# A change to a kernel

A Trainium2 kernel in Tile. Each change is traced through the code before it is run; then its result is given, and at the end why.

## The inputs

From the reference program:

~~~python
D_MODEL = 1024
BATCH = 1
SEQ = 512
DEPTH = 1
GRID_W = 64
CTX_LEN = 256
HEAD_DIM = 64
A_HEADS = 4
A_KV_HEADS = 2
A_WIDTH = A_HEADS * HEAD_DIM
A_KV_WIDTH = A_KV_HEADS * HEAD_DIM
HY_WIDTH = 256
HY_ORDER = 2
HY_IN = (HY_ORDER + 1) * HY_WIDTH
HY_BANDS = 16
HY_EMB_DIM = 1 + 2 * HY_BANDS
HY_HIDDEN = 64
HY_FILTER_CH = 2 * HY_ORDER * HY_WIDTH
HY_FAST_DECAY = 0.3
HY_SLOW_DECAY = 1.5
HY_TARGET = 1e-2
D_HEADS = 4
D_VALUE_DIM = 2 * HEAD_DIM
D_WIDTH = D_HEADS * D_VALUE_DIM
D_QK_WIDTH = D_HEADS * 2 * HEAD_DIM
MIX_WIDTH = A_WIDTH + HY_WIDTH + D_WIDTH
IN_SPLITS = (A_WIDTH, A_WIDTH + A_KV_WIDTH, A_WIDTH + 2 * A_KV_WIDTH, A_WIDTH + 2 * A_KV_WIDTH + HY_IN, A_WIDTH + 2 * A_KV_WIDTH + HY_IN + D_QK_WIDTH, A_WIDTH + 2 * A_KV_WIDTH + HY_IN + 2 * D_QK_WIDTH)
IN_WIDTH = A_WIDTH + 2 * A_KV_WIDTH + HY_IN + 2 * D_QK_WIDTH + D_WIDTH
D_FF = 2816
ROPE_THETA = 10000.0
Q_BLOCK = 128
EPS = 1e-6
kernel_name = 'hybrid_parallel_heads_flow_block'
~~~

The reference program's inputs, by name, type and shape:

~~~text
x: float32 [1, 512, 1024]
c: float32 [1, 1024]
ctx: float32 [1, 256, 1024]
c_ctx: float32 [1024]
norm1_g: float32 [1, 1024]
norm2_g: float32 [1, 1024]
w_mod: float32 [1, 1024, 6144]
b_mod: float32 [1, 6144]
w_in: float32 [1, 1024, 2816]
qn_a: float32 [1, 64]
kn_a: float32 [1, 64]
qn_d: float32 [1, 64]
kn_d: float32 [1, 64]
lam_q1: float32 [1, 64]
lam_k1: float32 [1, 64]
lam_q2: float32 [1, 64]
lam_k2: float32 [1, 64]
hy_conv_w: float32 [1, 3, 768]
hy_conv_b: float32 [1, 768]
hy_fw1: float32 [1, 33, 64]
hy_fb1: float32 [1, 64]
hy_fw2: float32 [1, 64, 64]
hy_fb2: float32 [1, 64]
hy_fw3: float32 [1, 64, 1024]
hy_fb3: float32 [1, 1024]
hy_freq: float32 [1, 64]
hy_bias: float32 [1, 2, 256]
g_out: float32 [1, 1024]
w_out: float32 [1, 1024, 1024]
w_up: float32 [1, 1024, 5632]
ffn_conv_w: float32 [1, 3, 2816]
ffn_conv_b: float32 [1, 2816]
w_down: float32 [1, 2816, 1024]
~~~

## The kernel

This version passes the check below. Parts that the changes do not touch are left out, as marked.

~~~python
import math
import numpy as np
import concourse.bass as bass
import concourse.tile as tile
from concourse import mybir
F32 = mybir.dt.float32
F32R = mybir.dt.float32r
AF = mybir.ActivationFunctionType
ALU = mybir.AluOpType
AX = mybir.AxisListType
PSUM = bass.MemoryType.PSUM
NOSYNC = mybir.DependencyInfo(mybir.DependencyClass.NoSync, mybir.DependencyReason.DATA)
P = 128
# ... lines 14 to 22 stand in the diff
D = 1024
T = 512
TC = 256
NK = D // P
# ... lines 27 to 33 left out
def block_kernel(tc, x, ctxt, small, ffs, wmod1, wmod2, whyd, wqkvd, woutd, wupd, wdownd,
                 fw1d, fw2d, fw3d, hbiasd, gains, identd, zTd, decayd, dftd, coefd, roped, out):
    nc = tc.nc
    V, S, G, T_ = nc.vector, nc.scalar, nc.gpsimd, nc.tensor
    dma = nc.sync.dma_start
    def pool(name, bufs=1, side="left", space=None):
# ... lines 40 to 49 left out
    def close(p):
        p_close.pop(id(p)).__exit__(None, None, None)
    def f(ap):
        return ap.bitcast(F32)
    def hi_of(dst, src, eng):
        if eng == "a":
            return S.copy(dst, src)
        elif eng == "v":
            V.tensor_copy(dst, src)
        else:
            G.tensor_scalar(dst, src, 1.0, 0.0, ALU.mult, ALU.add)
    def lo_of(dst, src, hi, eng):
        e = V if eng == "v" else G
        return e.tensor_tensor(dst, src, f(hi), ALU.subtract)
    def mm3(o, ah, al, bh, bl, start, stop):
        i0 = T_.matmul(o, ah, bh, start=start, stop=False)
        T_.matmul(o, ah, bl, start=False, stop=False)
        return i0, T_.matmul(o, al, bh, start=False, stop=stop)
    class Bank:
        def __init__(self, tile_):
            self.t, self.last = tile_, None
        def mm3(self, o, ah, al, bh, bl, stop):
            i0, i1 = mm3(o, ah, al, bh, bl, self.last is None, stop)
            if self.last is not None:
                tc.add_manual_dep(i0.ins, self.last.ins.name, NOSYNC, reason="order in the bank")
            self.last = i1
    cst = pool("cst")
    wp = pool("wp")
    tmp = pool("tmp")
    raw1 = pool("raw1")
    qk = pool("qk", side="right")
    dfp = pool("dfp", side="right")
    psB = pool("psB", space=PSUM)
    def pa(name):
        return psB.tile([P, 512], F32, tag="a", bufs=3, name=name)
# ... lines 85 to 91 stand in the diff
        def __init__(self, pl, units, heng, leng, rb=3, hb=2, tag="w", rpl=None):
            self.pl, self.units, self.heng, self.leng = pl, units, heng, leng
            self.rb, self.hb, self.tag = rb, hb, tag
            self.rpl, self.rtag = (rpl, "wr") if rpl is not None else (pl, tag + "r")
            self.raw, self.split = {}, {}
        def load(self, i):
            if i < len(self.units) and i not in self.raw:
                r = self.rpl.tile([P, 1024], F32, tag=self.rtag, bufs=self.rb, name=f"{self.tag}r{i}")
                dma(r, self.units[i])
                self.raw[i] = r
        def prep(self, i):
            if i < len(self.units) and i not in self.split:
                self.load(i)
                r = self.raw[i]
                h = self.pl.tile([P, 1024], F32R, tag=self.tag + "h", bufs=self.hb, name=f"{self.tag}h{i}")
                l = self.pl.tile([P, 1024], F32R, tag=self.tag + "l", bufs=self.hb, name=f"{self.tag}l{i}")
# ... lines 108 to 120 left out
    dma(smA, small)
    ident = cst.tile([P, P], F32, name="ident")
    dma(ident, identd)
    zT = fil1.tile([33, T], F32, name="zT")
    dma(zT, zTd)
    fw1 = fil1.tile([33, 64], F32, name="fw1")
    dma(fw1, fw1d)
    mraw = {}
    def mod1_load(*units):
        for i in units:
            mraw[i] = raw1.tile([P, 2048], F32, tag="r", bufs=4, name=f"mraw{i}")
            ins = dma(mraw[i], wmod1[i])
# ... lines 133 to 135 left out
    for h_ in range(2):
        dma(fw2[64 * h_:64 * h_ + 64], fw2d)
    fw3 = fil1.tile([65, 1024], F32, name="fw3")
    dma(fw3, fw3d)
# ... lines 140 to 143 left out
    dma(decay, decayd.rearrange("(a p) c -> p a c", p=P))
    mod1_load(1)
    hbias = fil.tile([1, 512], F32, name="hbias")
    dma(hbias, hbiasd)
    mod1_load(2)
    ones = cst.tile([P, P], F32, name="ones")
    V.memset(ones, 1.0)
    epsc = cst.tile([P, 1], F32, name="epsc")
    V.memset(epsc, EPS)
    mhalf = cst.tile([P, 64], F32, name="mhalf")
    V.memset(mhalf, -0.5)
    def rstd_of(o, ss, n, k):
        G.tensor_scalar(o, ss, 1.0 / n, EPS, ALU.mult, ALU.add)
        G.tensor_tensor(o, o, mhalf[:, :k], ALU.pow)
    cols = cst.tile([P, NCOL], F32, name="cols")
    t0 = pt("smAT")
    T_.transpose(t0[:, :NCOL], smA, ident[:NCOL, :NCOL])
    V.tensor_copy(cols, t0[:, :NCOL])
    sv = cst.tile([P, 16], F32, name="sv")
    S.activation(sv, cols[:, C_C:C_C + 16], AF.Silu)
    scol = fil.tile([P, 8, 32], F32, name="scol")
    G.memset(scol, 0.0)
# ... lines 166 to 173 left out
    def ftmp(name):
        return fil.tile([P, 512], F32, tag="tmp", bufs=8, name=name)
    def sin_layer(dst, ps, bcol, name):
        ar, kk = ftmp(name + "a")[:, :256], ftmp(name + "k")[:, :256]
        V.tensor_scalar(ar, ps, cols[:, bcol:bcol + 1], cols[:, C_FREQ:C_FREQ + 1], ALU.add, ALU.mult)
        V.tensor_scalar(kk, ar, 1.0 / TWO_PI, MAGIC, ALU.mult, ALU.add)
        V.tensor_scalar(kk, kk, -MAGIC, None, ALU.add)
        for cw in (CW1, CW2, CW3):
            V.scalar_tensor_tensor(ar, kk, -cw, ar, ALU.mult, ALU.add)
        ins = V.tensor_scalar(ar, ar, PI_LO, -PI_LO, ALU.min, ALU.max)
# ... lines 184 to 190 stand in the diff
    def mod1_columns():
        t0 = pt("modT")
        for i in range(4):
            T_.transpose(t0[:, i * P:(i + 1) * P], msb[:, i * P:(i + 1) * P], ident)
        return t0.rearrange("p (i j m) -> p i j m", i=4, j=4)[:, :, :, 0:2]
    dft = {}
    names = ("ce", "se", "co", "so", "ceT", "seT")
    def load_dft(g):
        if g < 2:
            stage = qk.tile([P, 4, 256], F32, tag=("yhn", "qa")[g], bufs=1, name=f"dft_{g}").rearrange("p a c -> p (a c)")
        else:
            stage = wp.tile([P, 1024], F32, tag="wr", bufs=3, name=f"dft_{g}")
        st = stage.rearrange("p (m a f) -> p m a f", m=2, a=2)
        dma(st, dftd[2 * g:2 * g + 2].rearrange("m (a p) f -> p m a f", p=P))
        h = dfp.tile([P, 2, 2, 256], F32R, name=f"dfh{g}")
        l = dfp.tile([P, 2, 2, 256], F32R, name=f"dfl{g}")
        hi_of(h, st, "a")
        lo_of(l, st, h, "p")
        for j in range(2):
            dft[names[2 * g + j]] = (h[:, j], l[:, j])
    ss = cst.tile([P, 6], F32, name="ss1")
    sx = cst.tile([P, 2, 6], F32, name="sx1")
    rs = cst.tile([P, 6], F32, name="rs1")
    xn = {}
    def x_load(a):
        xn[a] = big(f"xo{a}")
        dma(xn[a], x[a * P:(a + 1) * P, :] if a < 4 else ctxt[(a - 4) * P:(a - 3) * P, :])
    def normalise(a):
# ... lines 219 to 221 left out
        for j in range(2):
            junk = ftmp(f"xs{a}{j}") if a < 4 else hm_of(f"xs{a}{j}")
            S.activation(junk, xo[:, j * 512:(j + 1) * 512], AF.Square, accum_out=sx[:, j, a:a + 1])
        G.tensor_tensor(ss[:, a:a + 1], sx[:, 0, a:a + 1], sx[:, 1, a:a + 1], ALU.add)
        rstd_of(rs[:, a:a + 1], ss[:, a:a + 1], D, 1)
        G.tensor_scalar(xo, xo, rs[:, a:a + 1], 0.0, ALU.mult, ALU.add)
# ... lines 228 to 233 left out
    def fold_of(kind, i):
        src = sd[:, :, "sd".index(kind)]
        for nm, op, e in (("p", ALU.add, V), ("m", ALU.subtract, G if i else V)):
            o = ftmp(f"fp{kind}{nm}{i}")
            e.tensor_tensor(o, src[:, i], src[:, i + 2], op)
            h = fop.tile([P, 512], F32R, tag=f"fh{nm}{i}", bufs=1, name=f"fh{kind}{nm}{i}")
# ... lines 240 to 243 left out
    def transform(o, mat, m, src, parts=(1, 0)):
        mh, ml = dft[mat]
# ... lines 246 to 249 left out
    def spectrum(kind, mt, parts=(1, 0)):
# ... lines 251 to 259 left out
        if kind == "s":
# ... lines 261 to 263 left out
        for dst, cc, cs_ in todo:
            S.activation(dst, oc, AF.Copy, scale=coef[:, mt, cc:cc + 1])
            V.scalar_tensor_tensor(dst, os_, coef[:, mt, cs_:cs_ + 1], dst, ALU.mult, ALU.add)
    def transposed(grp, dh, dl, v, hm_tile):
        n = len(grp) * P
        for k in range(NK):
            t0 = pt(f"xT{v}{k}")
            for j, a in enumerate(grp):
                T_.transpose(t0[:, j * P:(j + 1) * P], xn[a][:, k * P:(k + 1) * P], ident)
            hm = hm_tile(f"hm{v}{k}")
            if k % 2:
                last[2] = V.tensor_scalar(hm[:, :n], t0[:, :n], gs1[:, v, k:k + 1], modc[:, k, v:v + 1], ALU.mult, ALU.add)
            else:
                S.activation(hm[:, :n], t0[:, :n], AF.Identity, scale=gs1[:, v, k:k + 1], bias=modc[:, k, v:v + 1])
            last[3] = hi_of(dh[:, k], hm[:, :n], "a")
            last[4 + k % 2] = lo_of(dl[:, k], hm[:, :n], dh[:, k], "p" if k % 2 else "v")
            yield
    order = tc.manual_schedule(engines={mybir.EngineType.PE})
    order.__enter__()
    lower, upper = slice(0, 64), slice(64, P)
    t0 = pa("f1")
    for h_, sl in ((0, lower), (1, upper)):
        T_.matmul(t0[sl, :256], fw1, zT[:, h_ * 256:(h_ + 1) * 256], start=True, stop=True)
# ... lines 287 to 289 left out
    h2 = fil1.tile([65, T], F32, name="h2")
    V.memset(h2[64:65], 1.0)
    t0 = pa("f2")
    for sl in (lower, upper):
        T_.matmul(t0[sl, :256], fw2[sl], h1[sl], start=True, stop=True)
# ... lines 295 to 300 left out
    dma(coef, coefd.rearrange("(m p) c -> p m c", p=P))
    mod1_load(4)
    for a in (2, 3):
        x_load(a)
    mod1_load(5)
    load_dft(1)
# ... lines 307 to 313 stand in the diff
            t0 = pa(f"f3_{a}{d}")
            T_.matmul(t0, h2[:, a * P:(a + 1) * P], fw3s[:, d], start=True, stop=True)
            V.tensor_tensor(sd[:, a, d].rearrange("p (o c) -> p o c", o=2), t0.rearrange("p (o c) -> p o c", o=2),
                            decay[:, a:a + 1, :].broadcast_to([P, 2, 256]), ALU.mult)
        habs = [ftmp(f"habs{a}{d}") for d in range(2)]
        for d in range(2):
            S.activation(habs[d], sd[:, a, d], AF.Abs)
# ... lines 321 to 323 left out
    def filter_norm(n):
        T_.matmul(l1, ones, hsum[aorder[n]], start=n == 0, stop=n == 3)
# ... lines 326 to 338 left out
    close(fil1)
# ... lines 340 to 344 left out
    V.scalar_tensor_tensor(hbias, l1[0:1], EPS, hbias, ALU.add, ALU.mult)
# ... lines 346 to 349 left out
    S.activation(nrm, l1, AF.Identity, bias=epsc)
# ... lines 351 to 361 left out
    S.copy(msb, mps)
# ... lines 363 to 366 left out
    modc = cst.tile([P, 16, 2], F32, name="modc")
# ... lines 368 to 394 left out
    yhn = qk.tile([P, 4, 256], F32, tag="yhn", bufs=1, name="yhn")
# ... lines 396 to 398 left out
    shy = Stream(wp, [whyd[i] for i in range(6)], lambda i: "a", lambda i: "v")
    with tc.issue_after(last[0].ins), tc.issue_after(loaded.ins):
        shy.get(0)
    for u in range(6):
# ... lines 403 to 410 left out
        ut = hyp.tile([P, T], F32, tag="ut", bufs=2, name=f"ut{u}")
        wc = lambda j: cols[:, C_HW + 6 * j + u:C_HW + 6 * j + u + 1]
        S.activation(ut, o, AF.Identity, bias=cols[:, C_HB + u:C_HB + u + 1], scale=wc(1))
        V.scalar_tensor_tensor(ut[:, 1:], o[:, :-1], wc(0), ut[:, 1:], ALU.mult, ALU.add)
        V.scalar_tensor_tensor(ut[:, :-1], o[:, 1:], wc(2), ut[:, :-1], ALU.mult, ALU.add)
        fo = hyp.tile([P, T], F32, tag="fo", bufs=1, name=f"ufo{u}")
# ... lines 417 to 423 left out
        t0 = pt(f"hyT{u}")
        for j in range(4):
            T_.transpose(t0[:, j * P:(j + 1) * P], fo[:, j * P:(j + 1) * P], ident)
# ... lines 427 to 434 left out
    with tc.issue_after(hT_end[0].ins), tc.issue_after(hT_end[1].ins):
        for a in (4, 5):
            normalise(a)
    for _ in transposed((4, 5), cTh, cTl, 1, hm_of):
# ... lines 439 to 445 stand in the diff
            cm, co_, sm, so_ = (("ce", 0, "se", 2), ("co", 2, "so", 0))[par]
            transform(vv[:, :256], cm, m, lambda i: (pmh[:, co_ + i], pml[:, co_ + i]))
            transform(vv[:, 256:], sm, m, lambda i: (pmh[:, so_ + i], pml[:, so_ + i]))
            v2 = vv.rearrange("p (w c) -> p w c", w=2)
            a1 = A14[:, 0:2, oc] if mt == 0 else A14[:, mt + 1:mt + 2, oc].broadcast_to([P, 2, 256])
            t1 = hyp.tile([P, 2, 256], F32, tag="t1", bufs=2, name=f"t1{order}{mt}")
            t2 = hyp.tile([P, 2, 256], F32, tag="t2", bufs=2, name=f"t2{order}{mt}")
# ... lines 453 to 456 left out
            yh_ = hyp.tile([P, 2, 256], F32R, tag="yh", bufs=2, name=f"yh{order}{mt}")
            yl_ = hyp.tile([P, 2, 256], F32R, tag="yl", bufs=2, name=f"yl{order}{mt}")
            hi_of(yh_, t1, "a")
            lo_of(yl_, t1, yh_, "p")
            for w_, (dst, mat) in enumerate((("P", "ceT"), ("M", "seT")) if par == 0 else (("M", "coT"), ("P", "soT"))):
                mh, ml = dft[mat]
                for tt in range(2):
                    sl = slice(tt * P, (tt + 1) * P)
                    PM[dst].mm3(PM[dst].t[:, tt * 256:(tt + 1) * 256], mh[:, m, sl], ml[:, m, sl],
                                yh_[:, w_], yl_[:, w_], mt == 3 and tt == 1)
        ms = hyp.tile([P, 512], F32, tag="t1", bufs=2, name=f"ms{order}")
        S.copy(ms, PM["M"].t)
        r = yhn if order else xg[0]
        fl = lambda t, a: t[:, a:a + 2].rearrange("p a c -> p (a c)")
        for a, op, e in ((0, ALU.add, V), (2, ALU.subtract, G)):
            t = hyp.tile([P, 512], F32, tag="t2", bufs=2, name=f"pm{order}{a}")
            V.tensor_tensor(t, PM["P"].t, ms, op)
            e.tensor_tensor(fl(r, a), t, fl(xg[order], a), ALU.mult)
# ... lines 475 to 485 left out
    ssh = cst.tile([P, 4], F32, name="ssh")
    for a in range(4):
        t = hyp.tile([P, 512], F32, tag="t1", bufs=2, name=f"yhsq{a}")
        S.activation(t[:, :256], yhn[:, a], AF.Square, accum_out=ssh[:, a:a + 1])
    rsh = cst.tile([P, 4], F32, name="rsh")
    rstd_of(rsh, ssh, 256, 4)
    for a in range(4):
        G.tensor_scalar(yhn[:, a], yhn[:, a], rsh[:, a:a + 1], 0.0, ALU.mult, ALU.add)
    close(hyp)
    close(dfp)
    yp = pool("yp", side="right")
    wx = pool("wx", side="right")
    vy = pool("vy", side="right")
    qd = qk.tile([P, 4, 512], F32, tag="qd", bufs=1, name="qd")
    qa = qk.tile([P, 4, 256], F32, tag="qa", bufs=1, name="qa")
    kd = [vy.tile([P, 6, 256], F32, tag=f"kd{i}", bufs=1, name=f"kd{i}") for i in range(2)]
    ka = vy.tile([P, 6, P], F32, name="ka")
    gbc = tmp.tile([P, 4, 64], F32, name="gbc")
    for i in range(4):
        dma(gbc[:, i, :], gains[i:i + 1, :].broadcast_to([P, 64]))
    rope = tmp.tile([P, 2, 4, 64], F32, name="rope")
    dma(rope, roped.rearrange("s (a p) d -> p s a d", p=P))
    def tables(i):
        a = tmp.tile([P, 4, 64], F32, tag="cg", bufs=2, name=f"cg{i}")
        b = tmp.tile([P, 4, 64], F32, tag="sg", bufs=2, name=f"sg{i}")
        gb = gbc[:, i:i + 1, :].broadcast_to([P, 4, 64])
        with tc.issue_after(hT_end[1].ins):
            G.tensor_tensor(a, rope[:, 0], gb, ALU.mult)
            G.tensor_tensor(b, rope[:, 1], gb, ALU.mult)
        return a, b
    def y_tile(name):
# ... lines 517 to 531 stand in the diff
        lo_of(ql, t0, qh, "v")
        dma(f(qs[0:64, 0]), f(qh[0:64]))
        dma(f(qs[64:P, 0]), f(ql[0:64]))
        dma(f(qs[0:64, 1]), f(ql[64:P]))
# ... lines 536 to 564 stand in the diff
            for j in range(2):
                hr = slice(64 * j, 64 * j + 64)
# ... lines 567 to 587 stand in the diff
    lp = cst.tile([P, 4], F32, name="lp")
    V.tensor_tensor(lp[:, 0:1], cols[:, C_LAM:C_LAM + 1], cols[:, C_LAM + 1:C_LAM + 2], ALU.mult)
    V.tensor_tensor(lp[:, 1:2], cols[:, C_LAM + 2:C_LAM + 3], cols[:, C_LAM + 3:C_LAM + 4], ALU.mult)
    t0 = pt("lamps")
    T_.matmul(t0[:, :2], ones, lp[:, 0:2], start=True, stop=True)
    V.tensor_copy(lp[:, 0:2], t0[:, :2])
    V.memset(lp[:, 2:4], math.e)
    G.tensor_tensor(lp[:, 0:2], lp[:, 2:4], lp[:, 0:2], ALU.pow)
    V.tensor_tensor(nlam, lp[:, 1:2], lp[:, 0:1], ALU.subtract)
    V.tensor_scalar(nlam, nlam, -LAM_INIT, None, ALU.add)
    Vt = []
    m2 = pool("m2", side="right")
# ... lines 600 to 605 stand in the diff
        if n == m2s["end"]:
            return
        m2s["n"] = n + 1
        g, k = n // NK, n % NK
        r = m2s["pl"].tile([P, D], F32, tag="mr", bufs=2, name=f"mraw{g}{k}")
        dma(r, wmod2[g, k])
        if k == 0:
            m2s["a"] = m2s["pl"].tile([P, D], F32, tag="ma", bufs=1, name=f"macc{g}")
            V.tensor_scalar(m2s["a"], r, sv[:, 0:1], None, ALU.mult)
        else:
            V.scalar_tensor_tensor(m2s["a"], r, sv[:, k:k + 1], m2s["a"], ALU.mult, ALU.add)
        if k == NK - 1:
            def due(a=m2s["a"]):
                t0 = m2s["ps"](f"mc{g}")
# ... lines 620 to 626 stand in the diff
    corder = (0, 1, 4, 2, 3, 5, 6, 7)
    tabs = {}
    for ci, ch in enumerate(corder):
        kv = ch in (2, 3, 5, 6, 7)
# ... lines 631 to 641 stand in the diff
                th, tl = (hTh, hTl) if b < 2 else (cTh, cTl)
                for j in range(2):
                    tt = (2 * b + j) if b < 2 else j
                    sl = slice(tt * P, (tt + 1) * P)
                    for kk in range(4):
# ... lines 647 to 652 stand in the diff
            kt0 = 2 + 2 * b if lat else 0
            bv = bank.rearrange("p (j g d) -> p j g d", j=2, g=4)
            b2 = bank.rearrange("p (j c) -> p j c", j=2)
            if ch in (0, 1, 2, 3, 4, 5):
# ... lines 657 to 663 left out
                t512 = lambda nm: big(f"{nm}{ch}{b}")[:, :2 * ngr * 64].rearrange("p (j g d) -> p j g d", j=2, g=ngr)
                sq = t512("sq")
                S.activation(sq, src, AF.Square)
                s8 = tmp.tile([P, 2, ngr], F32, tag="s8", bufs=2, name=f"s8{ch}{b}")
                V.tensor_reduce(s8, sq, AX.X, ALU.add)
                r8 = tmp.tile([P, 2, ngr], F32, tag="r8", bufs=2, name=f"r8{ch}{b}")
                rstd_of(r8.rearrange("p j g -> p (j g)"), s8.rearrange("p j g -> p (j g)"), 64, 2 * ngr)
                if isq:
                    G.tensor_scalar(r8, r8, QK_SCALE, 0.0, ALU.mult, ALU.add)
                if isq:
                    dst = (qa[:, 2 * b:2 * b + 2, :] if ch == 4 else qd[:, 2 * b:2 * b + 2, ch * 256:(ch + 1) * 256])
                elif ch == 5:
                    dst = ka[:, kt0:kt0 + 2, :]
                else:
                    dst = kd[ch - 2][:, kt0:kt0 + 2, :]
                dst4 = dst.rearrange("p j (g d) -> p j g d", d=64)
                r4 = r8.rearrange("p j g -> p j g").unsqueeze(3).broadcast_to([P, 2, ngr, 64])
                if lat:
                    ra, rb = t512("ra"), t512("rb")
                    for tg, tab in zip((ra, rb), tabs[ti]):
                        tb = tab[:, 2 * b:2 * b + 2, :].unsqueeze(2).broadcast_to([P, 2, ngr, 64])
                        V.tensor_tensor(tg, src, tb, ALU.mult)
                    swp = rb.rearrange("p j g (i w) -> p (j g i) w", w=2)[:, :, ::-1]
                    ras = ra.rearrange("p j g (i w) -> p (j g i) w", w=2)
                    G.tensor_tensor(ras, ras, swp, ALU.add)
                    G.tensor_tensor(dst4, ra, r4, ALU.mult)
                else:
# ... lines 691 to 693 left out
                    G.tensor_tensor(dst4, ra, r4, ALU.mult)
            if ch == 5:
                if b == 0:
                    for i in range(2):
                        t = vy.tile([P, 6, P], F32, name=f"va{i}")
                        G.memset(t, 0.0)
                        Vt.append(t)
                for i in range(2):
                    cs = slice(128 + 64 * i, 192 + 64 * i)
                    S.copy(Vt[i][:, kt0:kt0 + 2, 64 * i:64 * i + 64], b2[:, :, cs])
            if ch >= 6:
                if b == 0:
                    Vt += [vy.tile([P, 6, P], F32, tag=f"vd{ch}{i}", bufs=1, name=f"vd{ch}{i}") for i in range(2)]
                for i in range(2):
# ... lines 708 to 716 stand in the diff
    close(tmp)
    psC = pool("psC", space=PSUM)
    att = pool("att")
    def ps_y(name):
        return psC.tile([P, 512], F32, tag="y", bufs=1, name=name)
    def ps_t(name):
# ... lines 723 to 741 stand in the diff
            t = vy.tile([P, 2, 6, P], F32R, tag=f"kd{j}", bufs=1, name=f"vas{j}")
            hi_of(t[:, 0], Vt[j], "a")
            yield
            lo_of(t[:, 1], Vt[j], t[:, 0], "p")
            va_split.append(t)
            yield
    def at_tiles(m, kind, name):
        at = att.tile([P, 6, 256], F32R if kind == "a" else F32, tag="at", bufs=3, name="at" + name)
        if kind == "d":
            return at, None
        return at, [vy.tile([P, 3, 256], F32R, tag=f"vd{6 + m % 2}{i}", bufs=1, name=f"al{i}{name}") for i in range(2)]
    def natural(name, ysb):
        t0 = ps_t("yn" + name)
        for tt in range(4):
            T_.transpose(t0[:, tt * P:(tt + 1) * P], ysb[:, tt * P:(tt + 1) * P], ident)
        return t0
    def y3(name):
        return att.tile([P, 512], F32, tag="y3", bufs=3, name=name)
    Y = [None] * 8
    def y_out(slot, name, yn, rev=False):
        t0 = ps_t("yT" + name)
        for tt in range(4):
            T_.transpose(t0[:, tt * P:(tt + 1) * P], yn(tt), ident)
        yt = y_tile(f"Y{slot}")
# ... lines 766 to 769 left out
        for sl, h, l in parts:
            S.activation(h, t0[:, sl], AF.Copy, scale=gc)
        yield
# ... lines 773 to 775 left out
        yield
    def finish_d(h, yps, rr):
        ysb = y3(f"ysbd{h}")
        S.copy(ysb, yps)
        yield
        yn0 = natural(f"d{h}", ysb)
        yn, sq = y3(f"ynd{h}"), y3(f"ysqd{h}")
        S.copy(yn, yn0)
        S.activation(sq, yn, AF.Square)
        yield
        v4 = lambda t: t.rearrange("p (a d) -> p a d", a=4)
        s4 = att.tile([P, 3, 4], F32, tag="s4", bufs=2, name=f"s4d{h}")
        V.tensor_reduce(s4[:, 0], v4(sq), AX.X, ALU.add)
        V.tensor_tensor(s4[:, 1], rr[:, :, 0], rr[:, :, 0], ALU.mult)
        V.tensor_tensor(s4[:, 0], s4[:, 0], s4[:, 1], ALU.mult)
        rstd_of(s4[:, 2], s4[:, 0], P, 4)
        yield
        yield
        V.scalar_tensor_tensor(s4[:, 2], s4[:, 2], 1.0 - LAM_INIT, rr[:, :, 0], ALU.mult, ALU.mult)
        V.tensor_tensor(v4(yn), v4(yn), s4[:, 2].unsqueeze(2).broadcast_to([P, 4, P]), ALU.mult)
        yield
        yield from y_out(4 + h, f"d{h}", lambda tt: yn[:, tt * P:(tt + 1) * P])
    sta = att.tile([P, 4, 4], F32, name="sta")
    rra = att.tile([P, 4, 4], F32, name="rra")
    sa = att.tile([P, 3, 4], F32, name="sa")
    yna = {}
    def finish_a(b, yps):
        V.reciprocal(rra[:, :, 2 * b:2 * b + 2], sta[:, :, 2 * b:2 * b + 2])
        ysb = y3(f"ysba{b}")
        S.copy(ysb, yps)
        yield
        yn0 = natural(f"a{b}", ysb)
        yield
        yn = att.tile([P, 4, 2, 64], F32, name=f"yna{b}")
        V.tensor_tensor(yn, yn0.rearrange("p (a j d) -> p a j d", a=4, j=2),
                        rra[:, :, 2 * b:2 * b + 2].unsqueeze(3).broadcast_to([P, 4, 2, 64]), ALU.mult)
        yield
        sq = y3(f"ysqa{b}").rearrange("p (a c) -> p a c", a=4)
        S.activation(sq, yn.rearrange("p a j d -> p a (j d)"), AF.Square)
        yield
        V.tensor_reduce(sa[:, b], sq, AX.X, ALU.add)
        yna[b] = yn
        if b == 1:
            V.tensor_tensor(sa[:, 0], sa[:, 0], sa[:, 1], ALU.add)
            rstd_of(sa[:, 2], sa[:, 0], 256, 4)
            yield
            yield
            for b_ in range(2):
                yv = yna[b_].rearrange("p a j d -> p a (j d)")
                V.tensor_tensor(yv, yv, sa[:, 2].unsqueeze(2).broadcast_to([P, 4, P]), ALU.mult)
                yield
                yield from y_out(b_, f"a{b_}", lambda tt: yv[:, tt])
    steps = []
    for i, (kind, h) in enumerate(jobs):
        if kind == "d":
# ... lines 831 to 837 stand in the diff
        nm = f"{kind}{h}{tt}{j}{jj}"
# ... lines 839 to 863 stand in the diff
        if tt % 2 == 0 and hh == 0:
            state["at", n // 2] = at_tiles(n // 2, kind, nm)
        at, al = state["at", n // 2]
        sl = slice((tt % 2) * P, (tt % 2 + 1) * P)
        t0 = ps_t("T" + nm)
        for i in range(3):
            T_.transpose(t0[:, i * P:(i + 1) * P], p_[:, (3 * hh + i) * P:(3 * hh + i + 1) * P], ident)
# ... lines 871 to 873 left out
        if al:
            later.append(lambda: lo_of(al[hh][:, :, sl], tv, hi, "v"))
    def values(n):
        i, kind, h, tt, j = steps[n]
        hf_ = tt // 2
        at, al = state["at", n // 2]
        if ("y", i) not in state:
            state["y", i] = ps_y(f"y{kind}{h}")
        yps = state["y", i]
        o = yps[:, hf_ * 256:(hf_ + 1) * 256]
        for kt in range(3 * (tt % 2), 3 * (tt % 2) + 3):
            if kind == "d":
                T_.matmul(o, Vt[2 + h][:, kt], at[:, kt], start=kt == 0, stop=kt == 5)
            else:
                v = va_split[j]
# ... lines 889 to 895 stand in the diff
    def start(g):
        running.append(g)
    def advance():
        for g in list(running):
            try:
                next(g)
            except StopIteration:
                running.remove(g)
    wo = {}
    po = {}
    korder = (4, 5, 6, 7, 2, 3, 0, 1)
    def wo_unit(n_):
# ... lines 908 to 920 stand in the diff
    def po_of(tt, n):
        if (tt, n) not in po:
            if n:
                po[tt, n] = (ps_y, ps_t, ps_s, ps_y)[tt](f"o{tt}{n}")[:, :512]
            else:
                o = ps_s(f"o{tt}{n}")
                po[tt, n], po[tt + 1, n] = o[:, :512], o[:, 512:]
        return po[tt, n]
    def accumulate(tt, n, i0, i1):
        sl = slice(tt * P, (tt + 1) * P)
        for i in range(i0, i1):
# ... lines 932 to 939 stand in the diff
    order.__enter__()
    while n < len(steps) + D_V:
# ... lines 942 to 948 stand in the diff
            b = HY_AT.index(n)
            start(y_out(2 + b, f"h{b}", lambda tt, b=b: yhn[:, tt, b * P:(b + 1) * P], rev=True))
        late = n >= LATE
        if late:
            if on(D_T):
                for hh in range(2):
                    transposes(n - D_T, held[n - D_T][0], hh)
                held.pop(n - D_T)
            if n - 1 in waiting:
                held[n - 1] = waiting.pop(n - 1)()
            if on(D_C):
                combine(n - D_C, held[n - D_C])
            while later:
                later.pop(0)()
# ... lines 963 to 967 left out
        else:
            held[n] = front(n, 0)()
            if on(D_C):
                combine(n - D_C, held[n - D_C])
            advance()
            if on(D_T):
                transposes(n - D_T, held[n - D_T][0], 0)
            held[n] += front(n, 1)()
            if on(D_T):
                transposes(n - D_T, held.pop(n - D_T)[0], 1)
# ... lines 978 to 983 left out
        for tt, i in fill[:cnt]:
# ... lines 985 to 987 left out
    while running:
        advance()
    for tt, i in fill:
        accumulate(tt, 0, i, i + 1)
    order.__exit__(None, None, None)
# ... lines 993 to 998 stand in the diff
    up_ = pool("up")
    dp = pool("dp")
    x1 = x1p.tile([P, 4, D], F32, name="x1")
    h2h = h2p.tile([P, NK, T], F32R, name="h2h")
    h2l = h2p.tile([P, NK, T], F32R, name="h2l")
    for n_ in range(3, 8):
        wo_unit(n_)
    for tt in range(4):
        dma(x1[:, tt], x[tt * P:(tt + 1) * P, :])
    mrow = x1p.tile([P, D], F32, name="mrow")
    def spread(i, pst):
        for n in range(2):
            t0 = pst(f"mr{i}{n}")
            for k in range(4):
                src = mcol[:, 3 * i, 4 * n + k:4 * n + k + 1].broadcast_to([P, P])
                T_.transpose(t0[:, k * P:(k + 1) * P], src, ident)
            S.copy(mrow[:, n * 512:(n + 1) * 512], t0)
    spread(0, ps_t)
    ss2 = cst.tile([P, 3, 4], F32, name="ss2")
    rs2 = cst.tile([P, 4], F32, name="rs2")
    xn2 = {}
    def project(tt, n):
        o, ns = po_of(tt, n), slice(n * 512, (n + 1) * 512)
        t = dp.tile([P, 512], F32, tag="ot", bufs=2, name=f"ot{tt}{n}")
        V.tensor_tensor(t, o, mrow[:, ns], ALU.mult)
        V.tensor_tensor(x1[:, tt, ns], x1[:, tt, ns], t, ALU.add)
        S.activation(t, x1[:, tt, ns], AF.Square, accum_out=ss2[:, n, tt:tt + 1])
        if n:
            V.tensor_tensor(ss2[:, 2, tt:tt + 1], ss2[:, 0, tt:tt + 1], ss2[:, 1, tt:tt + 1], ALU.add)
            rstd_of(rs2[:, tt:tt + 1], ss2[:, 2, tt:tt + 1], D, 1)
    def normalise(pair):
        for tt in (2 * pair, 2 * pair + 1):
            xo = dp.tile([P, D], F32, tag="xo2", bufs=2, name=f"xo2{tt}")
            S.activation(xo[:, :512], x1[:, tt, :512], AF.Copy, scale=rs2[:, tt:tt + 1])
            V.tensor_scalar(xo[:, 512:], x1[:, tt, 512:], rs2[:, tt:tt + 1], None, ALU.mult)
            xn2[tt] = xo
    def modulate2(pair, k):
        hs = slice(pair * 256, pair * 256 + 256)
        t0 = ps_t(f"xT2{pair}{k}")[:, :256]
        for j in range(2):
            T_.transpose(t0[:, j * P:(j + 1) * P], xn2[2 * pair + j][:, k * P:(k + 1) * P], ident)
        hm = dp.tile([P, 256], F32, tag="hm2", bufs=2, name=f"hm2{pair}{k}")
# ... lines 1041 to 1044 left out
    su = Stream(up_, [wupd[i] for i in range(2 * NFF)], lambda i: "a", lambda i: "p" if i < 4 else "v", rb=3, hb=HB, tag="u", rpl=wp)
# ... lines 1046 to 1050 left out
    def up(i, w_, o, sl, ks=range(NK)):
# ... lines 1052 to 1054 left out
    order = tc.manual_schedule(engines={E_.PE})
    order.__enter__()
    for tt in range(0, 4, 2):
# ... lines 1058 to 1061 left out
    for tt in range(3):
# ... lines 1063 to 1074 left out
    for pair in range(2):
        hs = slice(pair * 256, pair * 256 + 256)
        k3 = 0
        for k in range(NK):
            while k2 < min(k + UP_AHEAD, NK):
                modulate2(pair, k2)
                k2 += 1
            for i in range(2):
                ks = (k,) if i == 0 or k > UP_LAG else () if k < UP_LAG else range(UP_LAG + 1)
                for w_ in range(2):
                    up(i, w_, halves[i][w_], hs, ks)
# ... lines 1086 to 1091 left out
    order.__exit__(None, None, None)
    close(dp)
    close(wx)
    close(yp)
    close(qk)
    ep = pool("ep")
    smB = ep.tile([88, P], F32, name="smB")
    dma(smB, ffs)
    fcol = ep.tile([P, 88], F32, name="fcol")
    gT = ep.tile([P, NFF, T], F32, name="gT")
    t0 = ps_y("smBT")
    T_.transpose(t0[:, :88], smB, ident[:88, :88])
    V.tensor_copy(fcol, t0[:, :88])
    m2s["pl"], m2s["ps"], m2s["end"] = ep, ps_y, 4 * NK
    for i in range(NFF):
        if 2 <= i < 20 and i % 2 == 0:
            mod2_step()
        if i == 20:
            spread(1, ps_y)
        oa, ov = halves[i] if i < 2 else pair_of(i)
        if i >= 2:
            for w_, o in enumerate((oa, ov)):
                up(i, w_, o, slice(0, T))
        wc = lambda j: fcol[:, 22 * j + i:22 * j + i + 1]
        t = ep.tile([P, T], F32, tag="ga", bufs=2, name=f"ga{i}")
        S.activation(t, oa, AF.Identity, bias=wc(3), scale=wc(1))
        V.scalar_tensor_tensor(t[:, 1:], oa[:, :-1], wc(0), t[:, 1:], ALU.mult, ALU.add)
        V.scalar_tensor_tensor(t[:, :-1], oa[:, 1:], wc(2), t[:, :-1], ALU.mult, ALU.add)
        ge = ep.tile([P, T], F32, tag="ge", bufs=2, name=f"ge{i}")
        S.activation(ge, t, AF.Gelu_apprx_tanh)
        V.tensor_tensor(gT[:, i], ge, ov, ALU.mult)
    close(psC)
# ... lines 1124 to 1126 left out
    sd = Stream(up_, [wdownd[i] for i in range(NFF)], lambda i: "a", lambda i: "v", rb=3, hb=HB, tag="u", rpl=wp)
    gs = {}
    def gsplit(k):
        if k not in gs:
            gh = ep.tile([P, T], F32R, tag="gh", bufs=HB, name=f"gh{k}")
            gl = ep.tile([P, T], F32R, tag="gl", bufs=HB, name=f"gl{k}")
# ... lines 1133 to 1149 left out
        for tt in range(4):
# ... lines 1151 to 1155 left out
    for tt in range(4):
# ... lines 1157 to 1207 left out
def _constants():
    f4 = np.float32
    n = 512
    order = np.concatenate([np.arange(256), np.arange(511, 255, -1)])
# ... lines 1212 to 1221 left out
    tt = (2 * np.arange(256) + 1)[:, None].astype(np.float64)
# ... lines 1223 to 1225 left out
    ce, se, co, so = np.cos(ae), np.sin(ae), np.cos(ao), np.sin(ao)
# ... lines 1227 to 1238 left out
    ident = np.eye(128, dtype=f4)
    return [np.ascontiguousarray(a.astype(f4)) for a in (ident, zT, decay, dft, coef, rope)]
def kernel(**inputs):
# ... lines 1242 to 1245 left out
    for n, a in enumerate(_lay_out(inputs)):
        arrays[f"in{n}_dram"] = a
        args.append(nc.dram_tensor(f"in{n}_dram", a.shape, F32, kind="ExternalInput").ap())
# ... lines 1249 to 1253 left out
~~~

## The check

Each version is built for the chip and then run in the instruction-level simulator with its race detector on. The run must end, and the outputs must be finite and agree with the reference within bounds. A version can fail by a data race, a semaphore race, a deadlock, NaN or inf, wrong values, a read of memory that it has not written, or a refusal by the build. The simulator fills memory that was never written with NaN and refuses most reads of bytes that still belong to an earlier tile. Tile gives a tile its slot at its first write; tiles of one tag take their slots in the order in which the code first writes them, while other ready work may be reordered; a deadlock over slots is found when the kernel is built.

## Change 1, to the kernel above

~~~diff
--- before.py
+++ after.py
@@ -14,9 +14,10 @@
 WO_LO = "ppppvvvv"
 D_C, D_T, D_V = 1, 3, 5
 LATE = 16
-PREP_AT = (0, 4, 7, 12, 17)
+EARLY = 3
+PREP_AT = (4, 7, 12, 17)
 VA_AT = 13
-HY_AT = (2, 3)
+HY_AT = (5, 6)
 WO_AT = (24, 26, 28)
 TAIL = (2, 0, 0, 0, 0, 0, 7, 0, 0, 2)
 UP_AT, UP_AHEAD, UP_NEXT, UP_LAG = 4, 5, 5, 2
@@ -85,7 +86,7 @@
     def pt(name):
         return psB.tile([P, 512], F32, tag="t", bufs=3, name=name)
     def pp(name):
-        return psB.tile([P, 512], F32, tag="p", bufs=2, name=name)
+        return psB.tile([P, 1024], F32, tag="p", bufs=1, name=name)
     def big(name):
         return tmp.tile([P, 1024], F32, tag="b", bufs=4, name=name)
     class Stream:
@@ -184,7 +185,8 @@
         for o, i in dst:
             S.activation(o, ar[i], AF.Sin)
         return ins
-    mps = pp("modc")
+    modl = pp("modl")
+    mps, l1 = modl[:, :512], modl[:, 512:]
     def mod1(k):
         for j in range(4):
             T_.matmul(mps[32 * j:32 * j + 32], scol[:, k], mraw[k][:, j * 512:(j + 1) * 512], start=k == 0, stop=k == 7)
@@ -307,7 +309,6 @@
     mod1_load(6)
     loaded = mod1_load(7)
     sd = fil.tile([P, 4, 2, 512], F32, name="sd")
-    l1 = pp("l1")
     hsum = {}
     def filter_part(a):
         for d in range(2):
@@ -439,7 +440,8 @@
         pass
     def conv(order, pmh, pml):
         oc = slice(order * 256, (order + 1) * 256)
-        PM = {"P": Bank(pp(f"P{order}")), "M": Bank(pp(f"M{order}"))}
+        pm = pp(f"PM{order}")
+        PM = {"P": Bank(pm[:, :512]), "M": Bank(pm[:, 512:])}
         for mt in range(4):
             par, m = mt // 2, mt % 2
             vv = pt(f"vv{order}{mt}")
@@ -517,15 +519,40 @@
         return yp.tile([P, 2, T], F32R, tag="y", bufs=8, name=name)
     def rows_of(t, n):
         return t.rearrange("p a c -> p (a c)")[:, :n]
-    def stack_q(name, tiles, ps, early, res):
+    jobs = [("d", h) for h in range(4)] + [("a", b) for b in range(2)]
+    prepared = [{} for _ in jobs]
+    sets = {}
+    def set_of(i):
+        w = i % 2
+        if w not in sets:
+            if w:
+                q = m2.tile([P, 1024], F32R, tag="ma", bufs=1, name="qsX")
+                k = wx.tile([P, 2, 1024], F32R, tag="x", bufs=1, name="ksX")
+                z = [m2.tile([P, 1024], F32R, tag="mr", bufs=2, name=f"kzX{j}")[:, :768] for j in range(2)]
+                q, k = q.rearrange("p (a c) -> p a c", a=2), [k[:, j, :768] for j in range(2)]
+            else:
+                q = att.tile([P, 2, T], F32R, name="qsY")
+                k = att.tile([P, 2, 768], F32R, name="ksY")
+                z = att.tile([P, 2, 768], F32R, name="kzY")
+                k, z = [k[:, j] for j in range(2)], [z[:, j] for j in range(2)]
+            for j in range(2):
+                G.memset(f(z[j][64 - 64 * j:128 - 64 * j]), 0.0)
+            sets[w] = q, k, z
+        return sets[w]
+    def unstacked(i, name):
+        if i == 1:
+            return tmp.tile([P, 1024], F32R, tag="b", bufs=4, name=name)
+        return att.tile([P, 1024], F32R, tag="qk", bufs=1, name=name)
+    def stack_q(i, name, tiles, ps):
+        res = prepared[i]
         t0 = ps("qT" + name)
         for tt in range(4):
             T_.transpose(t0[:, tt * P:(tt + 1) * P], tiles(tt), ident)
-        if early:
-            qhl, qs = y_tile("qhl" + name), y_tile("qs" + name)
-        else:
-            qhl = att.tile([P, 2, T], F32R, tag="qk", bufs=1, name="qhl" + name)
-            qs = att.tile([P, 2, T], F32R, tag="qs", bufs=2, name="qs" + name)
+        if i == 0:
+            qhl, res["kh"], qs = (y_tile(n + name) for n in ("qhl", "kh", "qs"))
+        else:
+            qhl = unstacked(i, "qhl" + name).rearrange("p (a c) -> p a c", a=2)
+            qs = set_of(i)[0]
         qh, ql = qhl[:, 0], qhl[:, 1]
         hi_of(qh, t0, "a")
         yield
@@ -536,29 +563,21 @@
         dma(f(qs[64:P, 1]), f(qh[64:P]))
         res["q"] = qs
         yield
-    kzs = []
-    def stack_k(name, tiles, ps, early, res):
-        if early:
-            kh, *ks, kz0, kz1 = (rows_of(y_tile(f"{n}{name}"), 768) for n in ("kh", "ks0", "ks1", "kz0", "kz1"))
+    def stack_k(i, name, tiles, ps):
+        res = prepared[i]
+        if i == 0:
+            kh = rows_of(res.pop("kh"), 768)
+            *ks, kz0, kz1 = (rows_of(y_tile(f"{n}{name}"), 768) for n in ("ks0", "ks1", "kz0", "kz1"))
             kz = [kz0, kz1]
             for j in range(2):
                 G.memset(f(kz[j][64 - 64 * j:128 - 64 * j]), 0.0)
         else:
-            kh = att.tile([P, 768], F32R, tag="qk", bufs=1, name="kh" + name)
-            ks = att.tile([P, 2, 768], F32R, tag="ks", bufs=2, name="ks" + name)
-            ks = [ks[:, 0], ks[:, 1]]
-            if len(kzs) < 2:
-                kz = att.tile([P, 2, 768], F32R, name="kz" + name)
-                for j in range(2):
-                    G.memset(f(kz[64 - 64 * j:128 - 64 * j, j]), 0.0)
-                kzs.append([kz[:, 0], kz[:, 1]])
-            else:
-                kzs.append(kzs[-2])
-            kz = kzs[-1]
+            kh = unstacked(i, "kh" + name)[:, :768]
+            _, ks, kz = set_of(i)
         for half in range(2):
             t0 = ps(f"kT{half}" + name)
-            for i in range(3):
-                T_.transpose(t0[:, i * P:(i + 1) * P], tiles(3 * half + i), ident)
+            for n in range(3):
+                T_.transpose(t0[:, n * P:(n + 1) * P], tiles(3 * half + n), ident)
             sl = slice(half * 384, half * 384 + 384)
             hi_of(kh[:, sl], t0[:, :384], "a")
             yield
@@ -567,21 +586,19 @@
                 lo_of(kz[j][hr, sl], t0[hr, :384], kh[hr, sl], "v")
             if half:
                 for j in range(2):
-                    for half in range(2):
-                        dma(f(ks[j][64 * half:64 * half + 64]), f(kh[64 * j:64 * j + 64]))
+                    for hf_ in range(2):
+                        dma(f(ks[j][64 * hf_:64 * hf_ + 64]), f(kh[64 * j:64 * j + 64]))
                 res["k"] = ks, kz
             yield
-    jobs = [("d", h) for h in range(4)] + [("a", b) for b in range(2)]
-    prepared = [{} for _ in jobs]
-    def prepare(i, ps, early=False):
+    def prepare(i, ps):
         kind, h = jobs[i]
         if kind == "d":
-            yield from stack_q(f"d{h}", lambda tt: qd[:, tt, h * P:(h + 1) * P], ps, early, prepared[i])
-            yield from stack_k(f"d{h}", lambda kt: kd[h // 2][:, kt, (h % 2) * P:(h % 2 + 1) * P], ps, early, prepared[i])
-        else:
-            yield from stack_q(f"a{h}", lambda tt: qa[:, tt, h * P:(h + 1) * P], ps, early, prepared[i])
+            yield from stack_q(i, f"d{h}", lambda tt: qd[:, tt, h * P:(h + 1) * P], ps)
+            yield from stack_k(i, f"d{h}", lambda kt: kd[h // 2][:, kt, (h % 2) * P:(h % 2 + 1) * P], ps)
+        else:
+            yield from stack_q(i, f"a{h}", lambda tt: qa[:, tt, h * P:(h + 1) * P], ps)
             if h == 0:
-                yield from stack_k("a", lambda kt: ka[:, kt], ps, early, prepared[i])
+                yield from stack_k(i, "a", lambda kt: ka[:, kt], ps)
             else:
                 prepared[i]["k"] = prepared[i - 1]["k"]
     nlam = cst.tile([P, 1], F32, name="nlam")
@@ -600,6 +617,8 @@
     mcol = cst.tile([P, 4, 8], F32, name="mcol")
     m2s = {"n": 0, "pl": m2, "end": 3 * NK}
     def mod2_step():
+        if m2s.pop("pause", False):
+            return
         if "due" in m2s:
             m2s.pop("due")()
         n = m2s["n"]
@@ -620,7 +639,40 @@
                 for i in range(NK):
                     T_.matmul(t0[:, 2 * i:2 * i + 2], a[:, i * P:(i + 1) * P], ones[:, 0:2], start=True, stop=True)
                 V.tensor_tensor(mcol[:, g], t0[:, 0:16:2], cols[:, C_BM + 8 * g:C_BM + 8 * g + 8], ALU.add)
-            m2s["due"] = due
+            m2s["due"], m2s["pause"] = due, True
+    def scores(s, qs, ks, kz, j, tt):
+        q2 = qs[:, j, tt * P:(tt + 1) * P]
+        for c0, c1 in ((0, 512), (512, 768)):
+            T_.matmul(s[:, c0:c1], q2, ks[j][:, c0:c1], start=True, stop=False)
+            T_.matmul(s[:, c0:c1], q2, kz[j][:, c0:c1], start=False, stop=True)
+    def exp_of(p_, mx, s, stat):
+        V.tensor_reduce(mx, s[:, :768], AX.X, ALU.max, negate=True)
+        S.activation(p_, s[:, :768], AF.Exp, bias=mx, scale=1.0, accum_out=stat)
+    def mix(pj, rr, st, ml):
+        V.reciprocal(rr, st)
+        V.scalar_tensor_tensor(ml, rr[:, 1:2], nlam, st[:, 0:1], ALU.mult, ALU.mult)
+        G.tensor_scalar(pj[1], pj[1], ml, 0.0, ALU.mult, ALU.add)
+        G.tensor_tensor(pj[0], pj[0], pj[1], ALU.add)
+    held = {}
+    state = {"st0": cst.tile([P, 4, 2], F32, name="std0"), "rr0": cst.tile([P, 4, 2], F32, name="rrd0")}
+    def early_step(e):
+        n, jj = divmod(e, 2)
+        if n >= EARLY:
+            return
+        qs, (ks, kz) = prepared[0]["q"], prepared[0]["k"]
+        s = pp(f"se{n}{jj}")
+        scores(s, qs, ks, kz, jj, n)
+        if jj:
+            p_ = big(f"pe{n}{jj}")[:, :768]
+        else:
+            p_ = f(rows_of(y_tile(f"pe{n}{jj}"), 768))
+            held[n] = []
+        mx = cst.tile([P, 1], F32, tag="mxe", bufs=2, name=f"mxe{n}{jj}")
+        exp_of(p_, mx, s, state["st0"][:, n, jj:jj + 1])
+        held[n].append(p_)
+        if jj:
+            ml = cst.tile([P, 1], F32, tag="mle", bufs=2, name=f"mle{n}")
+            mix(held[n], state["rr0"][:, n], state["st0"][:, n], ml)
     m2s["ps"] = pt
     corder0 = (0, 1, 4, 2, 3, 5, 6, 7)
     squ = Stream(wp, [wqkvd[2 * c_ + u] for c_ in corder0 for u in range(2)], lambda i: "a", lambda i: "v")
@@ -631,11 +683,15 @@
         banks = [pa(f"q{ch}L0"), pa(f"q{ch}L1")] + ([pa(f"q{ch}C")] if kv else [])
         banks = [Bank(t) for t in banks]
         if ci == 6:
-            for _ in prepare(0, pt, True):
+            for _ in prepare(0, pt):
                 pass
         for u in range(2):
-            for _ in range(2 if 2 * ci + u > 2 else 0):
+            for _ in range(0 if 2 * ci + u < 3 else 2 if ci < 3 else 3):
                 mod2_step()
+            if ci == 7 and u == 0:
+                while m2s["n"] < m2s["end"] or "due" in m2s:
+                    mod2_step()
+                nextp = prepare(1, pt)
             wh, wl = squ.get(2 * ci + u)
             wh, wl = (w.rearrange("p (k c) -> p k c", k=4) for w in (wh, wl))
             for b, bank in enumerate(banks):
@@ -647,6 +703,9 @@
                         k = 4 * u + kk
                         bank.mm3(bank.t[:, j * 256:(j + 1) * 256], th[:, k, sl], tl[:, k, sl], wh[:, kk], wl[:, kk],
                                  j == 1 and k == NK - 1)
+                if ci == 7:
+                    early_step(3 * u + b)
+                    next(nextp, None)
         for b, bank in enumerate(banks):
             bank = bank.t
             lat = b < 2
@@ -708,9 +767,8 @@
                     t = Vt[2 + 2 * (ch - 6) + i]
                     cs = slice(i * P, (i + 1) * P)
                     hi_of(t[:, kt0:kt0 + 2, :], b2[:, :, cs], "v" if i else "a")
-    while m2s["n"] < m2s["end"] or "due" in m2s:
-        mod2_step()
-    close(m2)
+    for _ in nextp:
+        pass
     close(psB)
     close(cTp)
     close(hTp)
@@ -723,19 +781,6 @@
         return psC.tile([P, 512], F32, tag="t", bufs=3, name=name)
     def ps_s(name):
         return psC.tile([P, 1024], F32, tag="s", bufs=2, name=name)
-    def scores(name, qs, ks, kz, j, tt):
-        s = ps_s("s" + name)
-        q2 = qs[:, j, tt * P:(tt + 1) * P]
-        for c0, c1 in ((0, 512), (512, 768)):
-            T_.matmul(s[:, c0:c1], q2, ks[j][:, c0:c1], start=True, stop=False)
-            T_.matmul(s[:, c0:c1], q2, kz[j][:, c0:c1], start=False, stop=True)
-        return s
-    def exp_of(name, s, stat):
-        mx = att.tile([P, 1], F32, tag="mx", bufs=4, name="mx" + name)
-        V.tensor_reduce(mx, s[:, :768], AX.X, ALU.max, negate=True)
-        p_ = att.tile([P, 768], F32, tag="p", bufs=7, name="p" + name)
-        S.activation(p_, s[:, :768], AF.Exp, bias=mx, scale=1.0, accum_out=stat)
-        return p_
     va_split = []
     def split_va():
         for j in range(2):
@@ -831,7 +876,6 @@
             steps += [(i, kind, h, tt, None) for tt in range(4)]
         else:
             steps += [(i, kind, h, 2 * hf_ + c, j) for hf_ in range(2) for j in range(2) for c in range(2)]
-    state = {}
     def front(n, jj):
         i, kind, h, tt, j = steps[n]
         qs, (ks, kz) = prepared[i]["q"], prepared[i]["k"]
@@ -839,25 +883,26 @@
         if kind == "a":
             if jj:
                 return lambda: []
-            s = scores(nm, qs, ks, kz, j, tt)
-            return lambda: [exp_of(nm, s, sta[:, tt, 2 * h + j:2 * h + j + 1])]
-        if tt == 0 and jj == 0:
-            state["st", i] = att.tile([P, 4, 2], F32, tag="st", bufs=2, name=f"std{h}")
-            state["rr", i] = att.tile([P, 4, 2], F32, tag="rr", bufs=3, name=f"rrd{h}")
-        st = state["st", i]
-        s = scores(nm, qs, ks, kz, jj, tt)
-        return lambda: [exp_of(nm, s, st[:, tt, jj:jj + 1])]
+            stat, j_ = sta[:, tt, 2 * h + j:2 * h + j + 1], j
+        else:
+            if f"st{i}" not in state:
+                state[f"st{i}"] = att.tile([P, 4, 2], F32, tag="st", bufs=2, name=f"std{h}")
+                state[f"rr{i}"] = att.tile([P, 4, 2], F32, tag="rr", bufs=3, name=f"rrd{h}")
+            stat, j_ = state[f"st{i}"][:, tt, jj:jj + 1], jj
+        s = ps_s("s" + nm)
+        scores(s, qs, ks, kz, j_, tt)
+        def rest():
+            mx = att.tile([P, 1], F32, tag="mx", bufs=4, name="mx" + nm)
+            p_ = att.tile([P, 768], F32, tag="p", bufs=7, name="p" + nm)
+            exp_of(p_, mx, s, stat)
+            return [p_]
+        return rest
     def combine(n, pj):
         i, kind, h, tt, j = steps[n]
-        if kind == "a":
+        if kind == "a" or n < EARLY:
             return
-        nm = f"{kind}{h}{tt}"
-        st, rr = state["st", i], state["rr", i]
-        V.reciprocal(rr[:, tt], st[:, tt])
-        ml = att.tile([P, 1], F32, tag="ml", bufs=4, name=f"ml{nm}")
-        V.scalar_tensor_tensor(ml, rr[:, tt, 1:2], nlam, st[:, tt, 0:1], ALU.mult, ALU.mult)
-        G.tensor_scalar(pj[1], pj[1], ml, 0.0, ALU.mult, ALU.add)
-        G.tensor_tensor(pj[0], pj[0], pj[1], ALU.add)
+        ml = att.tile([P, 1], F32, tag="ml", bufs=4, name=f"ml{kind}{h}{tt}")
+        mix(pj, state[f"rr{i}"][:, tt], state[f"st{i}"][:, tt], ml)
     def transposes(n, p_, hh):
         i, kind, h, tt, j = steps[n]
         nm = f"{kind}{h}{tt}{j}{hh}"
@@ -889,7 +934,7 @@
                 state["last"] = mm3(o, v[:, 0, kt], v[:, 1, kt], at[:, kt], al[kt // 3][:, kt % 3],
                                     j == 0 and kt == 0, j == 1 and kt == 5)[1]
         if tt % 2 and hf_ == 1 and j != 0:
-            start(finish_d(h, yps, state["rr", i]) if kind == "d" else finish_a(h, yps))
+            start(finish_d(h, yps, state[f"rr{i}"]) if kind == "d" else finish_a(h, yps))
     running = []
     later = []
     waiting = {}
@@ -908,13 +953,12 @@
         r = wp.tile([P, D], F32, tag="wr", bufs=3, name=f"or{n_}")
         dma(r, woutd[n_])
         if n_ in (2, 7):
-            pl, tg, bf = wx, "x", 1
-        elif n_ in (3, 4):
-            pl, tg, bf = dp, "o", 2
-        else:
-            pl, tg, bf = wp, "w", 2
-        h = pl.tile([P, D], F32R, tag=tg + "h", bufs=bf, name=f"oh{n_}")
-        l = pl.tile([P, D], F32R, tag=tg + "l", bufs=bf, name=f"ol{n_}")
+            h = wx.tile([P, 2, D], F32R, tag="x", bufs=1, name=f"ox{n_}")
+            h, l = h[:, 0], h[:, 1]
+        else:
+            pl, tg = (dp, "o") if n_ in (3, 4) else (wp, "w")
+            h = pl.tile([P, D], F32R, tag=tg + "h", bufs=2, name=f"oh{n_}")
+            l = pl.tile([P, D], F32R, tag=tg + "l", bufs=2, name=f"ol{n_}")
         hi_of(h, r, "a")
         lo_of(l, r, h, WO_LO[n_])
         wo[n_] = h.rearrange("p (k c) -> p k c", k=2), l.rearrange("p (k c) -> p k c", k=2)
@@ -932,8 +976,7 @@
             wh, wl = wo[4 * n + i // 2]
             y = Y[korder[i]]
             mm3(po_of(tt, n), y[:, 0, sl], y[:, 1, sl], wh[:, i % 2], wl[:, i % 2], i == 0, i == 7)
-    held = {}
-    n = 0
+    n = EARLY
     on = lambda d: 0 <= n - d < len(steps)
     E_ = mybir.EngineType
     order = tc.manual_schedule(engines={E_.PE, E_.DVE, E_.Activation})
@@ -942,7 +985,7 @@
         if n in WO_AT:
             wo_unit(WO_AT.index(n))
         if n in PREP_AT:
-            start(prepare(PREP_AT.index(n) + 1, ps_t))
+            start(prepare(PREP_AT.index(n) + 2, ps_t))
         if n == VA_AT:
             start(split_va())
         if n in HY_AT:
@@ -993,6 +1036,7 @@
     gs2 = cst.tile([P, 8], F32, name="gs2")
     V.scalar_tensor_tensor(gs2, mcol[:, 2], 1.0, cols[:, C_N2:C_N2 + 8], ALU.add, ALU.mult)
     close(att)
+    close(m2)
     close(vy)
     x1p = pool("x1p")
     h2p = pool("h2p")
~~~

### Trace

**Step 1. Hunks in order.**
- Constants: `EARLY = 3`; `PREP_AT` loses its first entry; `HY_AT` moves to (5, 6).
- `pp`: one slot of [P, 1024] (two banks) instead of two slots of one bank.
- `modl` holds `mps` and `l1`; `pp("l1")` is removed.
- `conv`: one `pm` tile, with the P and M banks as its halves.
- `jobs`/`prepared` move up; `set_of`, `unstacked`, `stack_q`, `stack_k` and `prepare` are rewritten; tiles from `m2` (ma, mr), `wx` (x), `att` and `tmp` (b).
- `mod2_step`: a `pause` flag is read at the top and set together with `due`.
- `scores`, `exp_of`, `mix` move up; `early_step` is new; `held` and `state` move up, with `std0`/`rrd0` in `cst`.
- Channel loop: `prepare(0, pt)`, new step counts, a `mod2_step` drain and `nextp` at `ci == 7`; `early_step(3 * u + b)`.
- After the loop: `nextp` is drained; `close(m2)` moves behind `close(att)`.
- `front`, `combine`, `finish_d` use the string keys and skip combines below `EARLY`.
- `wo_unit`: one `x` tile for units 2 and 7. The loop starts at `n = EARLY`.

**Step 2. PSUM in psB.** Tag a has 3 banks, t has 3, p has 1 × 2, so 8 of 8, as before. Does `start=k == 0` on `mps` clear bits of `l1`? `mps` is columns 0–511 of fp32, exactly one 2 KiB bank, and `l1` is the next one. The Trainium skill's PSUM page limits a `first_mm` clear to the bank that holds the output, so the two groups stay apart. The P and M halves of `pm` are separate banks in the same way. Each `V.tensor_tensor(t, PM["P"].t, ms, op)` still has one PSUM input. This holds.

**Step 3. yp slots.** Job 0 makes qhl, kh, qs, ks0, ks1, kz0, kz1: seven. `early_step` adds pe00, pe10, pe20: ten tiles over 8 slots. qhl and kh end with the stacking DMAs, before `res["k"]` is set, so pe10 and pe20 find room. The five operands live until `front(3, ·)` at n = 3. Y2 is started at n = 5, after those reads and after step 0's transposes at n = D_T = 3. No cycle appears.

**Step 4. Early steps.** At ci = 7 there are three banks, so e = 0..5: (n, jj) = (0,0), (0,1), … (2,1). Each uses the single p slot, released after its reduce and its Exp. Is `nlam` written? Its computation stands before the channel loop. `std0[:, n, jj]` is written by each `accum_out`; `V.reciprocal(rr, st)` runs only at jj = 1, with both columns present. Step 3 finds `"st0"` in `state` and fills row 3, so `finish_d` sees rows 0–3 of `rr0`. `G.tensor_tensor(pj[0], pj[0], pj[1], ALU.add)` is SBUF only, legal for GpSimd. Complete.

**Step 5. Held probabilities.** `pe{n}1` lies in `tmp`, which closes before the loop. Is it read afterwards? `combine` returns for `n < EARLY`, and `transposes` takes `held[..][0]`, the yp tile. Not read afterwards.

**Step 6. Set X.** qsX takes tag ma, and kzX0, kzX1 take tag mr in `m2`. The drain at ci = 7, u = 0 precedes `nextp = prepare(1, pt)`, so macc2 and the last two mraw tiles have had their last readers traced. Only the lower or upper half of each kz is memset; `lo_of(kz[j][hr, sl], …)` fills the other half. For jobs 1 and 3 that covers all 128 partitions and columns 0–767. ksX shares tag x with ox2: ksX's last read is in job 3 (steps 12–15), and unit 2 comes at n = 28. Job 5 uses qsX, with k from job 4 (set Y). Free by then.

**Step 7. Space.** att loses qs 4, ks 6 and kz 6 KiB, 16 in all; m2 stays open with 4 + 8 = 12 KiB. The net falls by about 4 KiB, less roughly 200 bytes in `cst`. x is 8 KiB against 4 + 4 before. On the right side m2 stands above vy and closes before it. No growth while `att` is open.

**Step 8. The pause flag, first use.** At k = 7 the step ends with `m2s["due"], m2s["pause"] = due, True`. The next call hits `if m2s.pop("pause", False): return`, and only the call after it runs `due`. A group now costs 8 + 1 calls before `due` runs in a tenth, where formerly the ninth call ran it. In the channel loop this is absorbed by `while m2s["n"] < m2s["end"] or "due" in m2s`: n = 24 with due and pause, one call drops pause, one runs `due`, exit. State after: n = 24, no due, no pause.

**Step 9. The pause flag, second use.** Does the fourth group have ten calls? After `m2s["end"] = 4 * NK` the feed-forward loop has `if 2 <= i < 20 and i % 2 == 0: mod2_step()`, so i = 2, 4, …, 18: nine calls.
- i = 2: n = 24, g = 3, k = 0.
- i = 10: n = 28, k = 4.
- i = 16: n = 31, k = 7; due and pause set.
- i = 18: pause is popped, return; `due` stays pending.
- i = 20: `spread(1, ps_y)`.

No call stands between i = 18 and i = 20 in the printed loop. `spread(1, …)` reads `mcol[:, 3 * i, …]` = `mcol[:, 3]`.

**Step 10. Who writes mcol[:, 3]?** The only printed writer is `V.tensor_tensor(mcol[:, g], …)` inside `due`, with g = 3. It has not been traced before the read. Python order fixes this, so no scheduling can restore it. `mcol` sits in `cst`, opened first and not reused before, so these 8 columns hold the fill value. `T_.transpose(t0…, src, ident)` takes NaN into PSUM, and `S.copy(mrow[…], t0)`, which is to fill `mrow`, the second gate row, reads it there. Omitted calls before `end` is raised would do nothing, since `n == m2s["end"]` returns.

**Step 11. Weighing.** The slots, banks, early softmax and pool order close on the printed lines. The one certain fault is the missing tenth call: on every schedule the second gate is read without its only writer having run. The bytes are never-written SBUF, which the simulator fills with NaN, so the expected first sign is NaN on the way through the transpose. A report as a read of unwritten memory is the close alternative. A build refusal from unseen lines is less likely.

Verdict before the run: it produces NaN or inf (chance of passing: 4 in 100).

### Result

The version produced NaN or inf.

~~~text
NonfiniteError: mr10_6236 has 65536 nan elements, 100%
~~~

## Trying a fix

Steps 9 and 10 found this fault. The name mr10 is `pst(f"mr{i}{n}")` for `spread(1, ps_y)` and n = 0, and 65536 is 128 × 512, that whole tile. A repair must supply the tenth `mod2_step()` call before `spread(1, ps_y)`; raising the bound keeps the pause.

~~~diff
--- before.py
+++ after.py
@@ -1149,5 +1149,5 @@
     m2s["pl"], m2s["ps"], m2s["end"] = ep, ps_y, 4 * NK
     for i in range(NFF):
-        if 2 <= i < 20 and i % 2 == 0:
+        if 2 <= i <= 20 and i % 2 == 0:
             mod2_step()
         if i == 20:
~~~

At i = 20 the pause is already gone, so the call runs `due`, writes `mcol[:, 3]` and returns at n = 32, before `spread(1, ps_y)` reads it. It adds no tile: mc3 takes the y slot just ahead of mr10 and mr11, in sequence. The run had already reached mr10, so the build and the slots held. What remains is a late value error or race that the NaN hid, possibly in the reused operand sets, which seems unlikely. Chance of passing: 90 in 100.

The patched version passed the check.

The patched version passed in the simulator, not run on a chip. The patch cures the fault: the pending `due` now writes `mcol[:, 3]` before `spread(1, ps_y)` reads it. It keeps the pause. Before the change the bodies of iterations 18 and 19 lay between `due` and the spread; now `due` runs directly before it. The try said that the patch adds no tile, but the call makes mc3 on tag y, which the failing version never made, so that run had not tested this slot; the pass does. The try also said that a repair must supply the tenth call; any change that runs the pending `due` before `spread(1, ps_y)`, such as no pause for the fourth group, would supply the writer too. The printed channel loop needs no such mend, since its calls exceed the 28 that three groups need.

## Why change 1 failed

The deciding rule is code order: in Tile, outside `tile_critical`, a read of a tile needs a writer that the code issues before it, and no schedule can supply one that comes later; here the code never issues it. Before the change, with no pause, the ninth call at i = 18 ran `due`, so the nine calls of the feed-forward loop were just enough.

A chip would be harmed too: the code leaves the second gate at whatever bytes SBUF held.

The trace in hindsight. The forecast was right. Step 9 decided it by counting nine calls against ten, and step 10 named the unwritten `mcol[:, 3]`; both hold.

Step 8 is false in "n = 24 with due and pause, one call drops pause, one runs `due`, exit". The loop makes 2 + 4 + 4 × 6 + 3 = 33 calls before that drain. Three groups need 28 (the third pause is call 27, the last `due` call 28), and 30 calls are done by the end of ci = 6. The drain makes no trip. The state given after it, n = 24 with nothing pending, is correct.

The patched version's pass leaves the early softmax, bank pairing and pool order of steps 2 to 7 unchallenged in the simulator.

To carry over. When a change makes a step-driven helper need one more call per group, recount the calls at every call site up to the first read of its result, including fixed-trip loops that the diff does not touch.
